# Two-layer mixer trunk with dense FFN and top-two mixture of experts

A Trainium2 kernel in Tile, and a series of changes to it. Each change is traced through the code, then its result is given.

The kernel keeps the residual `x` in SBUF, channels on partitions, and runs two layers: a mixer with cross-attention, mLSTM and RG-LRU branches, then a dense FFN in layer 0 and an eight-expert layer in layer 1. Most weights stream by DMA into the "raw" ring and are split into high and low F32R parts, and `passes` forms a product of split operands from three matmuls. PSUM is shared by two tags, "mm" and "ax", of four banks each, and Tile orders all engines by the dependencies on tiles. In `moe` up to 128 tokens per expert are gathered by selection matmuls, and experts 0 to 6 are added to `x` by `combine`. `tokens` transposes `x` into PSUM, `last` accumulates expert 7 onto it, `finish` normalises and stores, and a conditional `overflow` handles experts with more than 128 tokens.

## The inputs

The reference program's inputs, by name, type and shape:

~~~text
x: float32 [1, 256, 1024]
mem: float32 [1, 256, 1024]
norm_mix_g: float32 [2, 1024]
w_in: float32 [2, 1024, 8200]
conv_rg_w: float32 [2, 4, 1024]
conv_rg_b: float32 [2, 1024]
rg_w_a: float32 [2, 4, 256, 256]
rg_b_a: float32 [2, 1024]
rg_w_x: float32 [2, 4, 256, 256]
rg_b_x: float32 [2, 1024]
rg_lambda: float32 [2, 1024]
conv_ml_w: float32 [2, 4, 1024]
conv_ml_b: float32 [2, 1024]
ml_w_q: float32 [2, 4, 256, 256]
ml_w_k: float32 [2, 4, 256, 256]
ml_w_v: float32 [2, 4, 256, 256]
ml_b_i: float32 [2, 4]
ml_b_f: float32 [2, 4]
ml_norm_g: float32 [2, 1024]
mem_norm_g: float32 [2, 1024]
w_kv: float32 [2, 1024, 2048]
w_br_rg: float32 [2, 1024, 1024]
w_br_ml: float32 [2, 1024, 1024]
w_br_xa: float32 [2, 1024, 1024]
b_merge: float32 [2, 3072]
w_out: float32 [2, 1024, 1024]
norm_ffn_g: float32 [2, 1024]
ffn_w1: float32 [1, 1024, 3584]
ffn_w3: float32 [1, 1024, 3584]
ffn_w2: float32 [1, 3584, 1024]
router_w: float32 [1, 1024, 8]
router_b: float32 [1, 8]
moe_w1: float32 [1, 8, 1024, 3584]
moe_w3: float32 [1, 8, 1024, 3584]
moe_w2: float32 [1, 8, 3584, 1024]
final_norm_g: float32 [1024]
~~~

## The kernel

This version passes the check below. Parts that the changes do not touch are left out, as marked.

~~~python
from contextlib import ExitStack
import concourse.bass as bass
import concourse.tile as tile
from concourse import mybir
from concourse._compat import with_exitstack
F32 = mybir.dt.float32
F32R = mybir.dt.float32r
I32 = mybir.dt.int32
U32 = mybir.dt.uint32
AF = mybir.ActivationFunctionType
OP = mybir.AluOpType
AX = mybir.AxisListType
P = 128
T = 256
D = 1024
KB = D // P
L = 2
H = 4
HD = 256
FF = 3584
NF = FF // 512
NE = 8
EPS = 1e-6
BIG = 1.0e4
RAWS = 6
PARTS = 5
PAD = 128
WS_AT = (16, 48)
WM_AT = (0, 0)
EVERY = 3
AHEAD = ((1, 0, 0), (3, 0, 0), (1, 0, 1), (3, 0, 1), (2, 0, 0))
PER = 160
(V_NORM, V_RGW, V_RGB, V_BA, V_BX, V_LAM, V_MLW, V_MLB, V_MLG, V_MEMG, V_BM, V_FFN) = (
    0, 8, 40, 48, 56, 64, 72, 104, 112, 120, 128, 152)
V_FIN = L * PER
V_BI = V_FIN + 8
V_RB = V_BI + 8 * L
NV = V_RB + NE
C_ID, C_TS, C_TI, C_MB, C_IO = 0, 128, 256, 384, 512
NC_ = C_IO + T
S_Q, S_U, S_AX, S_AY, S_G, S_K, S_BR, S_OUT = 0, 2, 4, 6, 8, 14, 16, 22
@with_exitstack
def trunk(ctx, tc, xT, memT, vecs, consts, lin, linm, gif, bdw, rtw, f1, f3, f2, e1, e3, e2, fing, out):
    nc = tc.nc
    cp = ctx.enter_context(tc.tile_pool(name="cp", bufs=1))
    up = ctx.enter_context(tc.tile_pool(name="up", bufs=10))
    wp = ctx.enter_context(tc.tile_pool(name="wp", bufs=2))
    gp = ctx.enter_context(tc.tile_pool(name="gp", bufs=2))
    sp = ctx.enter_context(tc.tile_pool(name="sp", bufs=2))
    pp = ctx.enter_context(tc.tile_pool(name="pp", bufs=4, space=bass.MemoryType.PSUM))
    seq = [0]
    st = None
    def nm(s):
        seq[0] += 1
        return f"{s}{seq[0]}"
    def view(t, shape, at):
        size = 1
        for n in shape[1:]:
            size *= n
        t = t[:, at:at + size]
        n = [0, 0] + list(shape[2:])
        if len(shape) == 3:
            return t.rearrange("p (a b) -> p a b", b=n[2])
        if len(shape) == 4:
            return t.rearrange("p (a c b) -> p a c b", c=n[2], b=n[3])
        return t
    def unit(dt=F32, shape=(P, KB, T), name="u"):
        return up.tile(list(shape), dt, tag="u", name=nm(name))
    def bank(tag="mm"):
        return pp.tile([P, 512], F32, tag=tag, name=nm(tag))
    def small(shape, tag, dt=F32, bufs=2):
        return sp.tile(list(shape), dt, tag=tag, name=nm(tag), bufs=bufs)
    def scr(shape, dt=F32):
        return small(shape, "t2", dt, bufs=3)
    act = nc.scalar.activation
    dve = nc.vector
    stt = nc.vector.scalar_tensor_tensor
    vec = cp.tile([P, NV], F32, name="vec")
    con = cp.tile([P, NC_], F32, name="con")
    x = cp.tile([P, KB, T], F32, name="x")
    ident = con[:, C_ID:C_ID + P]
    ones = cp.tile([P, P], F32, name="ones")
    gfin = cp.tile([P, D], F32, name="gfin")
    def lcol(l, off, b):
        return vec[:, l * PER + off + b:l * PER + off + b + 1]
    def mm(o, lhsT, rhs, start, stop, **kw):
        nc.tensor.matmul(o, lhsT, rhs, start=start, stop=stop, **kw)
    def transpose(o, i):
        n = i.shape[0]
        nc.tensor.transpose(o, i, con[0:n, C_ID:C_ID + n])
    def passes(o, wh, wl, xh, xl, first, last, **kw):
        mm(o, wh, xh, first, False, **kw)
        mm(o, wh, xl, False, False, **kw)
        mm(o, wl, xh, False, last, **kw)
    def split(hi, lo, src):
        act(hi, src, AF.Copy)
        dve.tensor_sub(lo, src, hi.bitcast(F32))
    def wload(src):
        halves = []
        for hf in range(2):
            raw = wp.tile(list(src.shape)[1:], F32, tag="raw", name=nm("raw"), bufs=RAWS)
            nc.sync.dma_start(raw, src[hf])
            halves.append(raw)
        return halves
    def half(shape, tag, at):
        return view(wp.tile([P, 1024 + PAD], F32R, tag=tag, name=nm(tag), bufs=PARTS), shape, at)
    def wsplit(src, at):
        shape = list(src.shape)
        hi, lo = half(shape, "whi", at[0]), half(shape, "wlo", at[1])
        split(hi, lo, src)
        return hi, lo
    def gated(shape):
        return [gp.tile(list(shape), F32R, tag=tag, name=nm(tag), bufs=2) for tag in ("gh_", "gl_")]
    def ws_half(raw, xh, xl, ps):
        for h in range(2):
            wh, wl = wsplit(raw[:, h * 4:(h + 1) * 4], WS_AT)
            for j in range(2):
                for k in range(4):
                    kk = h * 4 + k
                    passes(ps[:, j * T:(j + 1) * T], wh[:, k, j * P:(j + 1) * P], wl[:, k, j * P:(j + 1) * P],
                           xh[:, kk], xl[:, kk], kk == 0 and j == 0, kk == KB - 1, skip_group_check=True)
    def ws_slab(src, xh, xl, done):
        raw = wload(src)
        for hf in range(2):
            ps = bank()
            ws_half(raw[hf], xh, xl, ps)
            done(hf * 2, ps)
    def wm_slab(src, xh, xl, done):
        raw = wload(src)
        pss = [bank(), bank()]
        for q in range(4):
            wh, wl = wsplit(raw[q // 2][:, (q % 2) * 2:(q % 2 + 1) * 2], WM_AT)
            for t in range(2):
                for k in range(2):
                    kk = q * 2 + k
                    passes(pss[t], xh[:, kk, t * P:(t + 1) * P], xl[:, kk, t * P:(t + 1) * P], wh[:, k], wl[:, k],
                           kk == 0, kk == KB - 1)
        for t in range(2):
            done(t, pss[t])
    def recip_sqrt(o, src, scale, shape):
        s = scr(shape)
        act(s, src, AF.Sqrt, bias=eps, scale=scale)
        dve.reciprocal(o, s)
    def rstd_of(src):
        sq = unit(name="sq")
        ps = bank("ax")
        for b in range(0, KB, 2):
            act(sq[:, b:b + 2], src[:, b:b + 2], AF.Square)
            dve.tensor_add(sq[:, b], sq[:, b], sq[:, b + 1])
            mm(ps[:, :T], ones, sq[:, b], b == 0, b == KB - 2)
        r = small((P, T), "rstd", bufs=1)
        recip_sqrt(r, ps[:, :T], 1.0 / D, (P, T))
        return r
    def norm_split(src, gcol):
        r = rstd_of(src)
        hi = unit(F32R, name="nh")
        lo = unit(F32R, name="nl")
        for b in range(KB):
            t = small((P, T), "nt", bufs=2)
            stt(t, src[:, b], gcol(b), r, op0=OP.mult, op1=OP.mult)
            split(hi[:, b], lo[:, b], t)
        return hi, lo
    def log1p(o, t, shape, tag):
        a = small(shape, tag + "a")
        s = small(shape, tag + "s")
        s2 = small(shape, tag + "q")
        dve.tensor_scalar_add(a, t, 2.0)
        dve.reciprocal(a, a)
        dve.tensor_mul(s, t, a)
        dve.tensor_mul(s2, s, s)
        dve.tensor_scalar_mul(a, s2, 1.0 / 17.0)
        for c in (15.0, 13.0, 11.0, 9.0, 7.0, 5.0, 3.0):
            stt(a, a, 1.0 / c, s2, op0=OP.add, op1=OP.mult)
        stt(o, a, 1.0, s, op0=OP.add, op1=OP.mult)
        dve.tensor_scalar_mul(o, o, 2.0)
    def mem_load(l):
        m = unit(name="mem")
        for b in range(0, KB, 4):
            nc.sync.dma_start(m[:, b:b + 4], memT[:, b:b + 4])
        return m
    def mem_split(l, m):
        mh = unit(F32R, name="memh")
        ml = unit(F32R, name="meml")
        sq = unit(name="sq")
        ps = bank("ax")
        for b in range(0, KB, 2):
            act(sq[:, b:b + 2], m[:, b:b + 2], AF.Square)
            for k in (b, b + 1):
                dve.tensor_scalar_mul(m[:, k], m[:, k], lcol(l, V_MEMG, k))
            split(mh[:, b:b + 2], ml[:, b:b + 2], m[:, b:b + 2])
            dve.tensor_add(sq[:, b], sq[:, b], sq[:, b + 1])
            mm(ps[:, :T], ones, sq[:, b], b == 0, b == KB - 2)
        r = small((P, T), "mrstd", bufs=1)
        recip_sqrt(r, ps[:, :T], 1.0 / D, (P, T))
        kT = unit(name="kT")
        v = unit(shape=(P, 2, D), name="v")
        rt = small((P, 2), "mrt", bufs=1)
        return mh, ml, r, rt, sq, kT, v
    def kv_slab(l, st, i):
        mh, ml, r, rt, sq, kT, v = st
        if i < 2:
            def done(b, ps):
                for j in range(2):
                    dve.tensor_mul(kT[:, i * 4 + b + j], ps[:, j * T:(j + 1) * T], r)
            ws_slab(lin[l, S_K + i], mh, ml, done)
            if i == 1:
                ps = bank("ax")
                for t in range(2):
                    for b in range(0, KB, 2):
                        mm(ps[:, t:t + 1], sq[:, b, t * P:(t + 1) * P], ones[:, 0:1], b == 0, b == KB - 2)
                recip_sqrt(rt, ps[:, 0:2], 1.0 / D, (P, 2))
        else:
            s = slice((i - 2) * 512, (i - 1) * 512)
            wm_slab(linm[l, i], mh, ml, lambda t, ps: act(v[:, t, s], ps, AF.Copy, scale=rt[:, t:t + 1]))
    def to_unit(dst, base):
        return lambda b, ps: act(dst[:, base + b:base + b + 2], ps.rearrange("p (b t) -> p b t", b=2), AF.Copy)
    def attention(l, kT, v, q, yh, yl):
        for h in range(H):
            ps = bank("ax")
            for t in range(2):
                for d in range(2):
                    mm(ps[:, t * T:(t + 1) * T], q[:, h * 2 + d, t * P:(t + 1) * P], kT[:, h * 2 + d], d == 0, d == 1)
            ps3 = ps.rearrange("p (t m) -> p t m", t=2)
            mx = small((P, 2), "amx")
# ... lines 225 to 246 left out
    def conv(dst, src, l, wo, bo):
        for b in range(KB):
            act(dst[:, b], src[:, b], AF.Identity, bias=lcol(l, bo, b), scale=lcol(l, wo + 24, b))
            for k in (2, 1, 0):
                s = 3 - k
                stt(dst[:, b, s:], src[:, b, :T - s], lcol(l, wo + 8 * k, b), dst[:, b, s:], op0=OP.mult, op1=OP.add)
    def bd_load(i, l):
        raw = wp.tile([P, 4, 2, 256], F32, tag="raw", name=nm("raw"), bufs=RAWS)
        nc.sync.dma_start(raw, bdw[l, i])
        return raw
    def pair(src):
        hi, lo = gated((P, 2, T))
        split(hi, lo, src)
        return hi, lo
    def bd_cm(w, g, s):
        ps = bank("ax")
        for j in range(2):
            c = slice(j * P, (j + 1) * P)
            for ib in range(2):
                passes(ps[:, j * T:(j + 1) * T], w[0][:, g, ib, c], w[1][:, g, ib, c], s[0][:, ib], s[1][:, ib],
                       ib == 0, ib == 1)
        return ps
    def bd_tm(ps, w, g, s, t, j):
        tk = slice(t * P, (t + 1) * P)
        for ib in range(2):
            passes(ps[:, j * 256:(j + 1) * 256], s[0][:, ib, tk], s[1][:, ib, tk], w[0][:, g, ib], w[1][:, g, ib],
                   ib == 0, ib == 1)
    def rg_a(l):
        lam = vec[:, l * PER + V_LAM:l * PER + V_LAM + 8]
        n = small((P, 8), "lmn")
        t = small((P, 8), "lmt")
        o = small((P, 8), "lmo")
        stt(n, lam, -1.0, lam, op0=OP.mult, op1=OP.max)
        act(t, n, AF.Exp, scale=-1.0)
        log1p(o, t, (P, 8), "lp")
        dve.tensor_scalar(n, lam, -1.0, 0.0, op0=OP.mult, op1=OP.max)
        dve.tensor_add(o, o, n)
        dve.tensor_scalar_mul(o, o, 8.0)
        return o
    def rglru(l, ax):
# ... lines 287 to 314 left out
        return xc
    def rg_out(l, xc, ay, yh, yl):
        for s in (slice(0, 4), slice(4, 8)):
            dve.tensor_mul(xc[:, s], xc[:, s], ay[:, s])
            split(yh[:, s], yl[:, s], xc[:, s])
    def mlstm(l, u, zps, o, yh, yl):
# ... lines 321 to 346 left out
        M = small((4, 256), "zM", bufs=1)
# ... lines 348 to 410 left out
        WT = []
        pden = bank("ax")
        for c in range(2):
# ... lines 414 to 417 left out
            E = scr((P, H, P))
# ... lines 419 to 470 left out
        for b in range(0, KB, 2):
# ... lines 472 to 475 left out
            for j in range(2):
                g = lcol(l, V_MLG, b + j)
                act(yh[:, b + j], ps[:, j * T:(j + 1) * T], AF.Copy, scale=g)
                stt(yl[:, b + j], ps[:, j * T:(j + 1) * T], g, yh[:, b + j].bitcast(F32), op0=OP.mult, op1=OP.subtract)
    def merge(l, br, hh, hl, yh, yl, mg, first):
        for s in range(2):
            rg = wload(lin[l, S_G + 2 * br + s])
            rb = wload(lin[l, S_BR + 2 * br + s])
            for hf in range(2):
                b = s * 4 + hf * 2
                pg = bank()
                ws_half(rg[hf], hh, hl, pg)
                sg = scr((P, 2, T))
                for j in range(2):
                    act(sg[:, j], pg[:, j * T:(j + 1) * T], AF.Sigmoid, bias=lcol(l, V_BM + 8 * br, b + j))
                pb = bank()
                ws_half(rb[hf], yh, yl, pb)
                pb3 = pb.rearrange("p (b t) -> p b t", b=2)
                if first:
                    dve.tensor_mul(mg[:, b:b + 2], sg, pb3)
                else:
                    dve.tensor_mul(sg, sg, pb3)
                    dve.tensor_add(mg[:, b:b + 2], mg[:, b:b + 2], sg)
    def mixer(l, kv, hh, hl, before, after):
        u = unit(name="mu")
        for s in range(2):
            ws_slab(lin[l, S_U + s], hh, hl, to_unit(u, 4 * s))
        gw = small((P, KB, 8), "gw", bufs=1)
        nc.scalar.dma_start(gw, gif[l])
        gh = half((P, KB, P), "whi", WS_AT[0])
        gl = half((P, KB, P), "wlo", WS_AT[1])
        nc.gpsimd.memset(gh.bitcast(F32), 0.0)
        nc.gpsimd.memset(gl.bitcast(F32), 0.0)
        split(gh[:, :, 0:8], gl[:, :, 0:8], gw)
        zps = bank("ax")
        for k in range(KB):
            passes(zps[:, :T], gh[:, k], gl[:, k], hh[:, k], hl[:, k], k == 0, k == KB - 1)
        zT = small((8, T), "zrw", bufs=1)
        dve.tensor_copy(zT, zps[0:8, :T])
        zps = bank("ax")
        for t in range(2):
            transpose(zps[:, t * 8:(t + 1) * 8], zT[:, t * P:(t + 1) * P])
        q = unit(name="q")
        for s in range(2):
            ws_slab(lin[l, S_Q + s], hh, hl, to_unit(q, 4 * s))
        xh = unit(F32R, name="xah")
        xl = unit(F32R, name="xal")
        attention(l, kv[0], kv[1], q, xh, xl)
        o = unit(shape=(P, 2, D), name="o")
        for s in range(2):
            wm_slab(linm[l, s], hh, hl, lambda t, ps: act(o[:, t, s * 512:(s + 1) * 512], ps, AF.Sigmoid))
        mh = unit(F32R, name="mlh")
        ml = unit(F32R, name="mll")
        mlstm(l, u, zps, o, mh, ml)
        ax = unit(name="ax")
        for s in range(2):
            ws_slab(lin[l, S_AX + s], hh, hl, to_unit(ax, 4 * s))
        xc = rglru(l, ax)
        ay = unit(name="ay")
        for s in range(2):
            ws_slab(lin[l, S_AY + s], hh, hl, lambda b, ps: act(
                ay[:, s * 4 + b:s * 4 + b + 2], ps.rearrange("p (b t) -> p b t", b=2), AF.Gelu_apprx_tanh))
        mg = unit(name="mg")
        merge(l, 2, hh, hl, xh, xl, mg, True)
        rh = unit(F32R, name="rgh")
        rl = unit(F32R, name="rgl")
        rg_out(l, xc, ay, rh, rl)
        merge(l, 1, hh, hl, mh, ml, mg, False)
        merge(l, 0, hh, hl, rh, rl, mg, False)
        if l == 0:
            nonlocal st
            st = mem_split(1, mem_load(1))
        gh_ = unit(F32R, name="mgh")
        gl_ = unit(F32R, name="mgl")
        for b in range(0, KB, 2):
            split(gh_[:, b:b + 2], gl_[:, b:b + 2], mg[:, b:b + 2])
        before(mg)
        raws = [wload(lin[l, S_OUT + s]) for s in range(2)]
        for b in range(0, KB, 2):
            ps = bank()
            ws_half(raws[b // 4][b % 4 // 2], gh_, gl_, ps)
            dve.tensor_add(x[:, b:b + 2], x[:, b:b + 2], ps.rearrange("p (b t) -> p b t", b=2))
            after(b)
    def ffn(l, hh, hl):
        ys = [bank("ax") for _ in range(4)]
        def second(c, gs):
            raw = wload(f2[c])
            for j in range(4):
                wh, wl = wsplit(raw[j // 2][:, j % 2], WS_AT)
                gh, gl = gs[j // 2]
                for d in range(KB):
                    o = ys[d // 2][:, (d % 2) * T:(d % 2 + 1) * T]
                    passes(o, wh[:, d * P:(d + 1) * P], wl[:, d * P:(d + 1) * P], gh[:, j % 2], gl[:, j % 2],
                           c == 0 and j == 0 and d % 2 == 0, c == NF - 1 and j == 3, skip_group_check=True)
# ... lines 570 to 591 left out
    def moe_in(l):
        rw = small((P, KB, NE), "gw", bufs=1)
        nc.scalar.dma_start(rw, rtw)
        for b in range(KB):
            dve.tensor_scalar_mul(rw[:, b], rw[:, b], lcol(l, V_FFN, b))
        ss = small((P, 2, 2), "mss", bufs=1)
        pl = bank()
        xt = [[bank("ax") for _ in range(2)] for _ in range(2)]
        def after(b0):
            for b in (b0, b0 + 1):
                for t in range(2):
                    tk = slice(t * P, (t + 1) * P)
                    transpose(xt[t][b // 4][:, (b % 4) * P:(b % 4 + 1) * P], x[:, b, tk])
                    mm(pl[:, t * NE:(t + 1) * NE], x[:, b, tk], rw[:, b], b == 0 and t == 0, b == KB - 1,
                       skip_group_check=True)
            if b0 % 4 == 2:
                for t in range(2):
                    jk = scr((P, 512))
                    act(jk, xt[t][b0 // 4], AF.Square, accum_out=ss[:, t, b0 // 4:b0 // 4 + 1])
        return pl, xt, ss, after
    def moe(l, pl, xt, ss):
# ... lines 613 to 615 left out
        def eload(w, e, c, every):
            if (w, e, c) in ahead:
                return ahead.pop((w, e, c))
            src = (e1, e2, e3)[w - 1][e, c]
            halves = []
            for hf in range(2):
                count[0] += 1
                shape = list(src.shape)[1:]
                if count[0] % every == 0:
                    raw = unit(shape=shape, name="rawu")
                else:
                    raw = wp.tile(shape, F32, tag="raw", name=nm("raw"), bufs=RAWS)
                nc.sync.dma_start(raw, src[hf])
                halves.append(raw)
            return halves
        for key in AHEAD:
            ahead[key] = eload(*key, 2)
        nc.scalar.dma_start(gfin, fing)
        dve.tensor_add(ss[:, :, 0], ss[:, :, 0], ss[:, :, 1])
        r = small((P, 2), "mr", bufs=1)
        recip_sqrt(r, ss[:, :, 0], 1.0 / D, (P, 2))
        lg = small((P, 2, NE), "lg", bufs=1)
        v8 = small((P, 2, 8), "v8", bufs=1)
        i8 = small((P, 2, 8), "i8", U32, bufs=1)
        fi = small((P, 2, 8), "fi", bufs=1)
        rb = vec[:, V_RB:V_RB + NE]
        for t in range(2):
            stt(lg[:, t], pl[:, t * NE:(t + 1) * NE], r[:, t:t + 1], rb, op0=OP.mult, op1=OP.add)
            dve.max(v8[:, t], lg[:, t])
            dve.max_index(i8[:, t], v8[:, t], lg[:, t])
        dve.tensor_copy(fi, i8)
        mask = small((P, 2, NE), "mk", bufs=1)
        ge = small((P, 2, NE), "ge", bufs=1)
        o1 = small((P, 2, NE), "o1", bufs=1)
        io = con[:, C_IO:C_IO + NE]
        for t in range(2):
            dve.tensor_scalar(mask[:, t], io, fi[:, t, 0:1], None, op0=OP.is_equal)
            dve.tensor_scalar(o1[:, t], io, fi[:, t, 1:2], None, op0=OP.is_equal)
        dve.tensor_add(mask, mask, o1)
        pc = bank()
        ts_ = con[:, C_TS:C_TS + P]
        mm(pc[:, 0:16], ts_, mask.rearrange("p t e -> p (t e)"), True, False, skip_group_check=True)
        mm(pc[:, 8:16], ones, mask[:, 0], False, True, skip_group_check=True)
        pm = small((P, 2, NE), "pm", bufs=1)
        stt(pm, pc[:, 0:16].rearrange("p (t e) -> p t e", t=2), 1.0, mask, op0=OP.add, op1=OP.mult)
        dve.tensor_scalar_add(pm, pm, -1.0)
        hth = unit(F32R, (P, 2, D), "hth")
        htl = unit(F32R, (P, 2, D), "htl")
        for t in range(2):
            for g in range(2):
                o = slice(g * 512, (g + 1) * 512)
                act(hth[:, t, o], xt[t][g], AF.Copy, scale=r[:, t:t + 1])
                stt(htl[:, t, o], xt[t][g], r[:, t:t + 1], hth[:, t, o].bitcast(F32), op0=OP.mult, op1=OP.subtract)
        gt = small((P, 2, 2), "gt", bufs=1)
        gd = small((P, 2, 1), "gd", bufs=1)
        dve.tensor_sub(gd, v8[:, :, 1:2], v8[:, :, 0:1])
        act(gt[:, :, 1:2], gd, AF.Exp)
        dve.tensor_scalar_add(gd, gt[:, :, 1:2], 1.0)
        dve.reciprocal(gt[:, :, 0:1], gd)
        dve.tensor_mul(gt[:, :, 1:2], gt[:, :, 1:2], gt[:, :, 0:1])
        for t in range(2):
            dve.tensor_sub(ge[:, t], mask[:, t], o1[:, t])
            dve.tensor_scalar_mul(ge[:, t], ge[:, t], gt[:, t, 0:1])
            stt(ge[:, t], o1[:, t], gt[:, t, 1:2], ge[:, t], op0=OP.mult, op1=OP.add)
        def select(sel, e, t, base):
            dve.tensor_scalar(sel, con[:, C_IO + base:C_IO + base + P], pm[:, t, e:e + 1], None, op0=OP.is_equal)
        def counts():
            pc = bank()
            for t in range(2):
                mm(pc[:, 0:8], ones, mask[:, t], t == 0, t == 1)
            cnt = small((P, 16), "cnt", bufs=1)
            cnti = small((P, 16), "cnti", I32, bufs=1)
            dve.tensor_copy(cnt[:, 0:8], pc[:, 0:8])
            dve.tensor_reduce(cnt[:, 8:9], cnt[:, 0:8], op=OP.max, axis=AX.X)
            dve.tensor_copy(cnti[:, 0:9], cnt[:, 0:9])
            return cnti
        def gather(pr):
            sel = scr((P, 2, 2, P), F32R)
            for t in range(2):
                for j in range(2):
                    select(sel[:, t, j], 2 * pr + j, t, 0)
            xh = unit(F32R, (P, KB, 256), "Xh")
            xl = unit(F32R, (P, KB, 256), "Xl")
            for b in range(0, KB, 2):
                ps = bank()
                for j in range(2):
                    o = ps[:, j * 256:(j + 1) * 256]
                    for n, src in enumerate((hth, htl)):
                        for t in range(2):
                            mm(o, src[:, t, (b + j) * P:(b + j + 1) * P], sel[:, t].rearrange("p e c -> p (e c)"),
                               n == 0 and t == 0, n == 1 and t == 1)
                for j in range(2):
                    o = ps[:, j * 256:(j + 1) * 256]
                    g = lcol(l, V_FFN, b + j)
                    act(xh[:, b + j], o, AF.Copy, scale=g)
                    stt(xl[:, b + j], o, g, xh[:, b + j].bitcast(F32), op0=OP.mult, op1=OP.subtract)
            return xh, xl, sel
        def scatter(pr, sel):
            sT = small((P, 2, T), "selT", F32R, bufs=1)
            gs = small((P, 2), "gs")
            ps = bank()
            pg = bank()
            for j in range(2):
                for t in range(2):
                    transpose(ps[:, j * T + t * P:j * T + (t + 1) * P], sel[:, t, j].bitcast(F32))
                for t in range(2):
                    mm(pg[:, j:j + 1], sel[:, t, j].bitcast(F32), ge[:, t, 2 * pr + j:2 * pr + j + 1], t == 0, t == 1)
            act(sT, ps.rearrange("p (e t) -> p e t", e=2), AF.Copy)
            dve.tensor_copy(gs, pg[:, 0:2])
            return sT, gs
        def wm(raw, xh, xl, cs, ps):
            for q in range(4):
                wh, wl = wsplit(raw[q // 2][:, (q % 2) * 2:(q % 2 + 1) * 2], WM_AT)
                for k in range(2):
                    kk = q * 2 + k
                    passes(ps, xh[:, kk, cs], xl[:, kk, cs], wh[:, k], wl[:, k], kk == 0, kk == KB - 1)
        def second(e, c, gT, ys, sc):
            raw = eload(2, e, c, EVERY)
            gh, gl = gT
            for j in range(4):
                wh, wl = wsplit(raw[j // 2][:, j % 2], WM_AT)
                for n in range(2):
                    passes(ys[n], gh[:, j], gl[:, j], wh[:, n * 512:(n + 1) * 512], wl[:, n * 512:(n + 1) * 512],
                           c == 0 and j == 0, c == NF - 1 and j == 3)
            if c == NF - 1:
                comb.append((e, ys, sc))
        def gated_split(e, ys, gs):
            yu = unit(F32R, (P, 2, 2, 512))
            yh, yl = yu[:, 0], yu[:, 1]
            g = gs[:, e % 2:e % 2 + 1]
            for n in range(2):
                act(yh[:, n], ys[n], AF.Copy, scale=g)
                stt(yl[:, n], ys[n], g, yh[:, n].bitcast(F32), op0=OP.mult, op1=OP.subtract)
            return yh, yl
        def combine(e, ys, sc):
            sT, gs = sc
            yh, yl = gated_split(e, ys, gs)
            for d in range(0, KB, 2):
                ps = bank()
                for j in range(2):
                    n, q = divmod(d + j, 4)
                    o = ps[:, j * T:(j + 1) * T]
                    mm(o, yl[:, n, q * P:(q + 1) * P], sT[:, e % 2], True, False)
                    mm(o, yh[:, n, q * P:(q + 1) * P], sT[:, e % 2], False, True)
                dve.tensor_add(x[:, d:d + 2], x[:, d:d + 2], ps.rearrange("p (b t) -> p b t", b=2))
        def tokens(t, tag):
            accs = [bank(tag), bank(tag)]
            for b in range(KB):
                mm(accs[b // 4][:, (b % 4) * P:(b % 4 + 1) * P], x[:, b, t * P:(t + 1) * P], ident, b % 4 == 0, False,
                   is_transpose=True, skip_group_check=True)
            return accs
        def last(e, ys, sc, accs):
            sT, gs = sc
            yh, yl = gated_split(e, ys, gs)
            for n in range(2):
                for y in (yh, yl):
                    for t in range(2):
                        mm(accs[t][n], sT[:, e % 2, t * P:(t + 1) * P], y[:, n], False, y is yl, skip_group_check=True)
        def finish(accs):
            fs = small((P, 2, 2), "mss", bufs=1)
            for n in range(2):
                for t in range(2):
                    jk = scr((P, 512))
                    act(jk, accs[t][n], AF.Square, accum_out=fs[:, t, n:n + 1])
            y = unit(shape=(P, 2, D), name="y")
            for t in range(2):
                fr = small((P, 1), "fr")
                dve.tensor_add(fr, fs[:, t, 0:1], fs[:, t, 1:2])
                recip_sqrt(fr, fr, 1.0 / D, (P, 1))
                for n in range(2):
                    o = slice(n * 512, (n + 1) * 512)
                    stt(y[:, t, o], accs[t][n], fr, gfin[:, o], op0=OP.mult, op1=OP.mult)
                    (nc.sync if n == 0 else nc.scalar).dma_start(out[t, :, o], y[:, t, o])
        pend = sc = None
        X = gather(0)
        for e in range(NE):
            if e % 2 == 0 and e:
                X = Xn
            xh, xl, sel = X
            cs = slice((e % 2) * P, (e % 2 + 1) * P)
            ys = None
            for c in range(NF):
                r1 = eload(1, e, c, EVERY)
                r3 = eload(3, e, c, EVERY)
                p1 = bank()
                wm(r1, xh, xl, cs, p1)
                s1 = scr((P, 512))
                act(s1, p1, AF.Silu)
                p3 = bank()
                wm(r3, xh, xl, cs, p3)
                dve.tensor_mul(s1, s1, p3)
                if pend is not None:
                    second(*pend)
                if c == 1 and comb:
                    combine(*comb.pop())
                if c == 0:
                    ys = [bank("ax"), bank("ax")]
                if c == 2 and e % 2 == 0:
                    sc = scatter(e // 2, sel)
                if c == 4 and e % 2 == 1 and e < NE - 1:
                    Xn = gather(e // 2 + 1)
                if c == 2 and e == 0:
                    cnti = counts()
                pt = bank()
                for j in range(4):
                    transpose(pt[:, j * P:(j + 1) * P], s1[:, j * P:(j + 1) * P])
                gh, gl = gated((P, 4, P))
                split(gh, gl, pt.rearrange("p (j c) -> p j c", j=4))
                pend = (e, c, (gh, gl), ys, sc)
                if e == NE - 1 and c == 3:
                    early = tokens(0, "ax")
        warm = small((P, 2), "warm", bufs=1)
        act(warm, s1[:, 0:2], AF.Sqrt, bias=eps, scale=0.0)
        second(*pend)
        accs = early, tokens(1, "mm")
        last(*comb.pop(), accs)
        finish(accs)
        def overflow(e):
            s2 = scr((P, 2, P), F32R)
            for t in range(2):
                select(s2[:, t], e, t, P)
            x2 = unit(shape=(P, KB, P))
            for b in range(0, KB, 4):
                ps = bank("ax")
                for j in range(4):
                    o = ps[:, j * P:(j + 1) * P]
                    for n, src in enumerate((hth, htl)):
                        for t in range(2):
                            mm(o, src[:, t, (b + j) * P:(b + j + 1) * P], s2[:, t], n == 0 and t == 0, n == 1 and t == 1)
                for j in range(4):
                    dve.tensor_scalar_mul(x2[:, b + j], ps[:, j * P:(j + 1) * P], lcol(l, V_FFN, b + j))
            s2T = scr((P, T))
            ps = bank("ax")
            for t in range(2):
                transpose(ps[:, t * P:(t + 1) * P], s2[:, t].bitcast(F32))
            for t in range(2):
                mm(ps[:, T:T + 1], s2[:, t].bitcast(F32), ge[:, t, e:e + 1], t == 0, t == 1)
            g2 = small((P, 1), "g2", bufs=1)
            dve.tensor_copy(s2T, ps[:, 0:T])
            dve.tensor_copy(g2, ps[:, T:T + 1])
            yo = unit(shape=(P, D))
            for c in range(NF):
                r1 = wload(e1[e, c])
                r3 = wload(e3[e, c])
                r2 = wload(e2[e, c])
                p1 = bank()
                p3 = bank()
                for raw, o in ((r1, p1), (r3, p3)):
                    for k in range(KB):
                        mm(o, x2[:, k], raw[k // 4][:, k % 4], k == 0, k == KB - 1)
                s1 = scr((P, 512))
                act(s1, p1, AF.Silu)
                dve.tensor_mul(s1, s1, p3)
                pt = bank("ax")
                for j in range(4):
                    transpose(pt[:, j * P:(j + 1) * P], s1[:, j * P:(j + 1) * P])
                gT = scr((P, 4, P))
                dve.tensor_copy(gT, pt.rearrange("p (j c) -> p j c", j=4))
                for n in range(2):
                    ps = bank("ax")
                    cols = slice(n * 512, (n + 1) * 512)
                    for j in range(4):
                        mm(ps, gT[:, j], r2[j // 2][:, j % 2, cols], j == 0, j == 3)
                    if c == 0:
                        dve.tensor_scalar_mul(yo[:, cols], ps, g2)
                    else:
                        stt(yo[:, cols], ps, g2, yo[:, cols], op0=OP.mult, op1=OP.add)
            for t in range(2):
                for n in range(2):
                    mm(accs[t][n], s2T[:, t * P:(t + 1) * P], yo[:, n * 512:(n + 1) * 512], False, True, skip_group_check=True)
        mx = nc.values_load(cnti[0:1, 8:9], min_val=0, max_val=T)
        with tc.If(mx > P):
            for e in range(NE):
                ce = nc.values_load(cnti[0:1, e:e + 1], min_val=0, max_val=T)
                with tc.If(ce > P):
                    overflow(e)
            finish(accs)
    eps = sp.tile([P, PAD], F32, name="eps", tag="eps", bufs=1)[:, 0:1]
    dve.memset(eps, EPS)
    dve.memset(ones, 1.0)
    nc.sync.dma_start(vec, vecs)
    m = mem_load(0)
    st = mem_split(0, m)
    kv_slab(0, st, 0)
    nc.sync.dma_start(x, xT)
    nc.sync.dma_start(con, consts)
    hh, hl = norm_split(x, lambda b: lcol(0, V_NORM, b))
    for i in range(1, 4):
        kv_slab(0, st, i)
    kv = st[5:]
    for l in range(L):
        if l == 1:
            hh, hl = norm_split(x, lambda b: lcol(l, V_NORM, b))
            kv_slab(1, st, 2)
            kv_slab(1, st, 3)
        if l == 0:
            mixer(l, kv, hh, hl, lambda mg: None, lambda b: None)
        else:
            hold = []
            def before(mg):
                warm = small((P, 2), "warm", bufs=1)
                act(warm, mg[:, 0, 0:2], AF.Sqrt, bias=eps, scale=0.0)
                hold.extend(moe_in(1))
            mixer(l, kv, hh, hl, before, lambda b: hold[3](b))
        if l == 0:
            hh, hl = norm_split(x, lambda b: lcol(0, V_FFN, b))
            kv_slab(1, st, 0)
            kv_slab(1, st, 1)
            ffn(0, hh, hl)
            kv = st[5:]
        else:
            moe(1, *hold[:3])
_SHAPE = (1, T, D)
def _lay(inputs):
    import numpy as np
    a = {k: np.asarray(v) for k, v in inputs.items()}
    f = np.float32
    def cm(m):
        return np.ascontiguousarray(m.T.reshape(KB, P, -1).transpose(1, 0, 2))
    def cols(v):
        return v.reshape(-1, P).T
    def ws(w):
        n = w.shape[1] // 512
        return w.reshape(KB, P, n, 2, 256).transpose(2, 3, 1, 0, 4)
    def wm(w):
        n = w.shape[1] // 512
        return w.reshape(2, 4, P, n, 512).transpose(3, 0, 2, 1, 4)
    def wd(w):
        n = w.shape[0] // 512
        return w.reshape(n, 2, 2, P, D).transpose(0, 1, 3, 2, 4)
    vs = []
    for l in range(L):
# ... lines 948 to 959 left out
    for l in range(L):
        w, kv = a["w_in"][l], a["w_kv"][l]
        lin.append(np.concatenate([ws(m) for m in (
            w[:, 4104:5128], w[:, 2048:3072], w[:, 0:1024], w[:, 1024:2048], w[:, 5128:8200], kv[:, :D],
            a["w_br_rg"][l], a["w_br_ml"][l], a["w_br_xa"][l], a["w_out"][l])], 0))
        linm.append(np.concatenate([wm(w[:, 3072:4096]), wm(kv[:, D:])], 0))
        gif.append(w[:, 4096:4104].reshape(KB, P, 8).transpose(1, 0, 2))
        bdw.append(np.stack([a[k][l].reshape(4, 2, P, 256).transpose(2, 0, 1, 3) for k in (
            "rg_w_a", "rg_w_x", "ml_w_q", "ml_w_k", "ml_w_v")]))
    c = np.ascontiguousarray
    return {
        "xT": cm(a["x"][0]), "memT": cm(a["mem"][0]), "vecs": vecs, "consts": c(consts), "lin": np.stack(lin),
        "linm": np.stack(linm), "gif": np.stack(gif), "bdw": np.stack(bdw),
        "rtw": c(a["router_w"][0].reshape(KB, P, NE).transpose(1, 0, 2)),
        "f1": c(ws(a["ffn_w1"][0])), "f3": c(ws(a["ffn_w3"][0])), "f2": c(wd(a["ffn_w2"][0])),
        "e1": np.stack([wm(m) for m in a["moe_w1"][0]]), "e3": np.stack([wm(m) for m in a["moe_w3"][0]]),
        "e2": np.stack([wd(m) for m in a["moe_w2"][0]]),
        "fing": c(np.broadcast_to(a["final_norm_g"][None], (P, D))),
    }
def kernel(**inputs):
    import numpy as np
    import concourse.bacc as bacc
    from concourse.bass_utils import run_bass_kernel_spmd
    arrays = _lay(inputs)
    nc = bacc.Bacc("TRN2", target_bir_lowering=False, num_devices=1, dynamic_dma_scratch_size=2048)
    args = [nc.dram_tensor(k, v.shape, mybir.dt.from_np(v.dtype), kind="ExternalInput").ap() for k, v in arrays.items()]
    args.append(nc.dram_tensor("out", (2, P, D), F32, kind="ExternalOutput").ap())
    with tile.TileContext(nc) as tc:
        trunk(tc, *args)
    r = run_bass_kernel_spmd(nc, [arrays], core_ids=[0])
    y = np.asarray(r.results[0]["out"])
    return y.reshape(_SHAPE)
~~~

## The check

Each version is built for the chip and then run in the instruction-level simulator with its race detector on. The run must end, and the outputs must be finite and agree with the reference within bounds. A version can fail by a data race (a PSUM bank conflict among them), a semaphore race, a deadlock, NaN or inf, wrong values, a read of memory that it has not written, or a refusal by the build. The simulator fills memory that was never written with NaN and refuses most reads of bytes that still belong to an earlier tile. Tile gives a tile its slot at its first write; tiles of one tag take their slots in the order in which the code first writes them, while other ready work may be reordered; a deadlock over slots is found when the kernel is built.

## Change 1, to the kernel above

~~~diff
--- before.py
+++ after.py
@@ -761,8 +761,7 @@
         def tokens(t, tag):
             accs = [bank(tag), bank(tag)]
             for b in range(KB):
-                mm(accs[b // 4][:, (b % 4) * P:(b % 4 + 1) * P], x[:, b, t * P:(t + 1) * P], ident, b % 4 == 0, False,
-                   is_transpose=True, skip_group_check=True)
+                transpose(accs[b // 4][:, (b % 4) * P:(b % 4 + 1) * P], x[:, b, t * P:(t + 1) * P])
             return accs
         def last(e, ys, sc, accs):
             sT, gs = sc
~~~

The change makes `tokens` call the `transpose` helper for each 128-column block instead of issuing `mm` with `is_transpose=True` and explicit start and stop flags. Two things are to be checked: whether all four column blocks of each bank in `accs` still have their written-bits set when the `start=False` matmuls of `last` arrive, and whether the identity slice taken by `transpose` matches `ident`.

`tokens` fills each bank of `accs` with four 128-column blocks, `b % 4` from 0 to 3, 512 fp32 in all. The helper `transpose` passes no start or stop flag, so each block goes out as its own group, opened by a first matmul. The Trainium skill's PSUM page says that a first matmul clears the written-bits of the whole 2 KiB bank on the quadrants it writes and leaves the data, and that an fp32 transpose sets the bits of its own columns. After block 3, blocks 0 to 2 hold `x` with clear bits; block 3 alone has them set.

For the identity, n = `i.shape[0]` = 128, so `con[0:n, C_ID:C_ID + n]` equals `ident`.

`last` then writes all 512 columns of `accs[t][n]` with start `False`. The `yh` matmul overwrites blocks 0 to 2 and adds to block 3; the `yl` matmul adds everywhere. Six of a token's eight blocks lose `x`. `finish` takes its mean square over those columns too, so the surviving blocks are scaled wrongly as well, and the output values are wrong.

Verdict: it gives wrong values.

Result: the version gave wrong values.

~~~text
output 0 (1, 256, 1024): relative error 1.002e+00 (under 2e-2 is asked for); farthest at (0, 136, 916): -8.902003288269043 for -4.3979811668396
~~~

## Change 2, to the kernel above

~~~diff
--- before.py
+++ after.py
@@ -866,23 +866,22 @@
                 s1 = scr((P, 512))
                 act(s1, p1, AF.Silu)
                 dve.tensor_mul(s1, s1, p3)
-                pt = bank("ax")
+                pt = bank()
                 for j in range(4):
                     transpose(pt[:, j * P:(j + 1) * P], s1[:, j * P:(j + 1) * P])
                 gT = scr((P, 4, P))
                 dve.tensor_copy(gT, pt.rearrange("p (j c) -> p j c", j=4))
-                for n in range(2):
-                    ps = bank("ax")
-                    cols = slice(n * 512, (n + 1) * 512)
-                    for j in range(4):
-                        mm(ps, gT[:, j], r2[j // 2][:, j % 2, cols], j == 0, j == 3)
-                    if c == 0:
-                        dve.tensor_scalar_mul(yo[:, cols], ps, g2)
-                    else:
-                        stt(yo[:, cols], ps, g2, yo[:, cols], op0=OP.mult, op1=OP.add)
-            for t in range(2):
-                for n in range(2):
-                    mm(accs[t][n], s2T[:, t * P:(t + 1) * P], yo[:, n * 512:(n + 1) * 512], False, True, skip_group_check=True)
+                for j in range(4):
+                    for n in range(2):
+                        mm(ys[n], gT[:, j], r2[j // 2][:, j % 2, n * 512:(n + 1) * 512], c == 0 and j == 0, c == NF - 1 and j == 3)
+            yo = unit(shape=(P, D))
+            for n in range(2):
+                dve.tensor_scalar_mul(yo[:, n * 512:(n + 1) * 512], ys[n], g2)
+            for d in range(0, KB, 2):
+                ps = bank()
+                for j in range(2):
+                    mm(ps[:, j * T:(j + 1) * T], yo[:, (d + j) * P:(d + j + 1) * P], s2T, True, True)
+                dve.tensor_add(x[:, d:d + 2], x[:, d:d + 2], ps.rearrange("p (b t) -> p b t", b=2))
         mx = nc.values_load(cnti[0:1, 8:9], min_val=0, max_val=T)
         with tc.If(mx > P):
             for e in range(NE):
~~~

The change makes `overflow` accumulate its second product in `ys`, take `pt` from the "mm" tag, and add the scattered result to `x` rather than to `accs`. Two things are to be checked: whether the "ax" tag has a free slot for each `bank("ax")` in `overflow` while `ys` and `early` are held, and whether the rows added to `x` reach what `finish(accs)` reads.

`overflow` assigns no `ys`, so its `mm(ys[n], ...)` uses the variable of `moe`, bound for e = 7 by `ys = [bank("ax"), bank("ax")]`. `bank` passes no `bufs`, so "ax" has the four slots of `pp`. Two hold this `ys`; two hold `early = tokens(0, "ax")`.

A slot returns after its tile's last access. For `ys` that access is now inside the conditional block, in the last `overflow`; for `early` it is the `finish(accs)` that closes `with tc.If(mx > P):`. The first `overflow` must write `ps = bank("ax")`, the bank that feeds `x2`, ahead of both. With 4 of 4 slots held, `ps` waits for `ys` or `early`, and those wait for instructions of the same block that come after `ps`. The circle is closed and the build finds a deadlock.

At the second place, `accs` received its copy of `x` in `tokens`, and `finish(accs)` takes the token values from those banks, not from `x`, so rows added to `x` afterwards are lost. That fault needs a run; the build stops before it.

Verdict: it deadlocks.

Result: the version deadlocked.

~~~text
DeadlockException: Deadlock detected!
Tile ax3606_20212 (needed by I-20207, BassTileConditionalBlock from kernel.py::889) is waiting for a slot of tag 'ax' of pool 'pp' (bufs=4); all of that tag's slots are held by ax3352_19155, ax3353_19156, ax3470_19633, ax3471_19634.
If the tiles on a line above must be live at the same time, raise bufs= for their tag or give some of them another tag.
  line 986, in kernel: with tile.TileContext(nc) as tc:
~~~

## Change 3, to the kernel above

~~~diff
--- before.py
+++ after.py
@@ -25,6 +25,7 @@
 RAWS = 6
 PARTS = 5
 PAD = 128
+WARM = 16
 WS_AT = (16, 48)
 WM_AT = (0, 0)
 EVERY = 3
@@ -175,19 +176,29 @@
         dve.tensor_scalar_mul(o, o, 2.0)
     def mem_load(l):
         m = unit(name="mem")
-        for b in range(0, KB, 4):
-            nc.sync.dma_start(m[:, b:b + 4], memT[:, b:b + 4])
+        for b in range(0, KB, 2):
+            (nc.scalar if b == 2 and l == 0 else nc.sync).dma_start(m[:, b:b + 2], memT[:, b:b + 2])
+            if b == 0 and l == 0:
+                first.append(wp.tile([P, KB, 256], F32, tag="raw", name=nm("raw"), bufs=RAWS))
+                nc.sync.dma_start(first[0][:, 0:4], lin[0, S_K][0][:, 0:4])
+        if l == 0:
+            nc.sync.dma_start(first[0][:, 4:8], lin[0, S_K][0][:, 4:8])
+            first.append(wp.tile([P, KB, 256], F32, tag="raw", name=nm("raw"), bufs=RAWS))
+            nc.sync.dma_start(first[1], lin[0, S_K][1])
         return m
     def mem_split(l, m):
         mh = unit(F32R, name="memh")
         ml = unit(F32R, name="meml")
         sq = unit(name="sq")
+        for k in range(KB):
+            g = lcol(l, V_MEMG, k)
+            act(mh[:, k], m[:, k], AF.Copy, scale=g)
+            stt(ml[:, k], m[:, k], g, mh[:, k].bitcast(F32), op0=OP.mult, op1=OP.subtract)
+        return mh, ml, sq
+    def mem_stats(l, m, mh, ml, sq):
         ps = bank("ax")
         for b in range(0, KB, 2):
             act(sq[:, b:b + 2], m[:, b:b + 2], AF.Square)
-            for k in (b, b + 1):
-                dve.tensor_scalar_mul(m[:, k], m[:, k], lcol(l, V_MEMG, k))
-            split(mh[:, b:b + 2], ml[:, b:b + 2], m[:, b:b + 2])
             dve.tensor_add(sq[:, b], sq[:, b], sq[:, b + 1])
             mm(ps[:, :T], ones, sq[:, b], b == 0, b == KB - 2)
         r = small((P, T), "mrstd", bufs=1)
@@ -196,13 +207,15 @@
         v = unit(shape=(P, 2, D), name="v")
         rt = small((P, 2), "mrt", bufs=1)
         return mh, ml, r, rt, sq, kT, v
+    def kv_done(st, i):
+        def done(b, ps):
+            for j in range(2):
+                dve.tensor_mul(st[5][:, i * 4 + b + j], ps[:, j * T:(j + 1) * T], st[2])
+        return done
     def kv_slab(l, st, i):
         mh, ml, r, rt, sq, kT, v = st
         if i < 2:
-            def done(b, ps):
-                for j in range(2):
-                    dve.tensor_mul(kT[:, i * 4 + b + j], ps[:, j * T:(j + 1) * T], r)
-            ws_slab(lin[l, S_K + i], mh, ml, done)
+            ws_slab(lin[l, S_K + i], mh, ml, kv_done(st, i))
             if i == 1:
                 ps = bank("ax")
                 for t in range(2):
@@ -544,7 +557,8 @@
         merge(l, 0, hh, hl, rh, rl, mg, False)
         if l == 0:
             nonlocal st
-            st = mem_split(1, mem_load(1))
+            m1 = mem_load(1)
+            st = mem_stats(1, m1, *mem_split(1, m1))
         gh_ = unit(F32R, name="mgh")
         gl_ = unit(F32R, name="mgl")
         for b in range(0, KB, 2):
@@ -729,6 +743,15 @@
                 for k in range(2):
                     kk = q * 2 + k
                     passes(ps, xh[:, kk, cs], xl[:, kk, cs], wh[:, k], wl[:, k], kk == 0, kk == KB - 1)
+        def second_by_half(e, c, gT, ys, sc):
+            raw = eload(2, e, c, EVERY)
+            gh, gl = gT
+            w = [wsplit(raw[j // 2][:, j % 2], WM_AT) for j in range(4)]
+            for n in range(2):
+                o = slice(n * 512, (n + 1) * 512)
+                for j in range(4):
+                    passes(ys[n], gh[:, j], gl[:, j], w[j][0][:, o], w[j][1][:, o], False, j == 3)
+            comb.append((e, ys, sc))
         def second(e, c, gT, ys, sc):
             raw = eload(2, e, c, EVERY)
             gh, gl = gT
@@ -785,7 +808,7 @@
                 for n in range(2):
                     o = slice(n * 512, (n + 1) * 512)
                     stt(y[:, t, o], accs[t][n], fr, gfin[:, o], op0=OP.mult, op1=OP.mult)
-                    (nc.sync if n == 0 else nc.scalar).dma_start(out[t, :, o], y[:, t, o])
+                    nc.sync.dma_start(out[t, :, o], y[:, t, o])
         pend = sc = None
         X = gather(0)
         for e in range(NE):
@@ -826,7 +849,7 @@
                     early = tokens(0, "ax")
         warm = small((P, 2), "warm", bufs=1)
         act(warm, s1[:, 0:2], AF.Sqrt, bias=eps, scale=0.0)
-        second(*pend)
+        second_by_half(*pend)
         accs = early, tokens(1, "mm")
         last(*comb.pop(), accs)
         finish(accs)
@@ -893,10 +916,19 @@
     eps = sp.tile([P, PAD], F32, name="eps", tag="eps", bufs=1)[:, 0:1]
     dve.memset(eps, EPS)
     dve.memset(ones, 1.0)
-    nc.sync.dma_start(vec, vecs)
+    nc.scalar.dma_start(vec, vecs)
+    first = []
     m = mem_load(0)
+    pw = bank("ax")
+    for _ in range(WARM):
+        mm(pw[:, 0:P], ones, ones, True, True)
     st = mem_split(0, m)
-    kv_slab(0, st, 0)
+    ps0 = [bank(), bank()]
+    ws_half(first[0], st[0], st[1], ps0[0])
+    st = mem_stats(0, m, *st)
+    ws_half(first[1], st[0], st[1], ps0[1])
+    kv_done(st, 0)(0, ps0[0])
+    kv_done(st, 0)(2, ps0[1])
     nc.sync.dma_start(x, xT)
     nc.sync.dma_start(con, consts)
     hh, hl = norm_split(x, lambda b: lcol(0, V_NORM, b))
@@ -914,7 +946,7 @@
             hold = []
             def before(mg):
                 warm = small((P, 2), "warm", bufs=1)
-                act(warm, mg[:, 0, 0:2], AF.Sqrt, bias=eps, scale=0.0)
+                act(warm, mg[:, KB - 1, 0:2], AF.Sqrt, bias=eps, scale=0.0)
                 hold.extend(moe_in(1))
             mixer(l, kv, hh, hl, before, lambda b: hold[3](b))
         if l == 0:
~~~

The change reorders the opening loads, splits the memory statistics into `mem_stats`, adds warm-up matmuls, and runs the last second product by halves in `second_by_half`. Two things are to be checked: whether the four `whi` and four `wlo` tiles held together in `second_by_half` fit within `PARTS`, and whether `ps0` is complete and scaled by the `r` of `mem_stats` when `kv_done` writes `kT`.

`second_by_half` calls `wsplit` four times before its matmuls, and each call takes one "whi" and one "wlo" tile. Both tags have `bufs=PARTS`, 5 slots, so the four held together fit. Their slots come from tiles of earlier slabs, released by matmuls that need nothing from this function. `pend` is (7, 6, ...) here, so start `False` equals the old `c == 0 and j == 0`, stop `j == 3` equals the old stop, and `ys[0]` and `ys[1]` are separate banks that each still receive j = 0 to 3 in order.

`first[0]` is filled by two DMAs, blocks 0:4 and 4:8, and `first[1]` by one. Each `ws_half` issues 2 × 2 × 4 × 3 = 48 matmuls into one bank of `ps0`. `mem_split` no longer scales `m` in place, so `mem_stats` squares the raw `m`, as the statistic requires, and returns `r` at index 2 and `kT` at index 5. `kv_done` reads those indices with `b` = 0 and 2, filling `kT` blocks 0 to 3. Its multiply reads `ps0` and `r`, and Tile orders it after the writers of both.

Verdict: it passes the check.

Result: the version passed the check.

## Change 4, on top of change 3

~~~diff
--- before.py
+++ after.py
@@ -662,9 +662,9 @@
         ge = small((P, 2, NE), "ge", bufs=1)
         o1 = small((P, 2, NE), "o1", bufs=1)
         io = con[:, C_IO:C_IO + NE]
-        for t in range(2):
-            dve.tensor_scalar(mask[:, t], io, fi[:, t, 0:1], None, op0=OP.is_equal)
-            dve.tensor_scalar(o1[:, t], io, fi[:, t, 1:2], None, op0=OP.is_equal)
+        ios = io[:, None, :].to_broadcast([P, 2, NE])
+        dve.tensor_tensor(mask, ios, fi[:, :, 0:1].to_broadcast([P, 2, NE]), op=OP.is_equal)
+        dve.tensor_tensor(o1, ios, fi[:, :, 1:2].to_broadcast([P, 2, NE]), op=OP.is_equal)
         dve.tensor_add(mask, mask, o1)
         pc = bank()
         ts_ = con[:, C_TS:C_TS + P]
@@ -675,22 +675,29 @@
         dve.tensor_scalar_add(pm, pm, -1.0)
         hth = unit(F32R, (P, 2, D), "hth")
         htl = unit(F32R, (P, 2, D), "htl")
-        for t in range(2):
-            for g in range(2):
+        for g in range(2):
+            for t in range(2):
                 o = slice(g * 512, (g + 1) * 512)
                 act(hth[:, t, o], xt[t][g], AF.Copy, scale=r[:, t:t + 1])
-                stt(htl[:, t, o], xt[t][g], r[:, t:t + 1], hth[:, t, o].bitcast(F32), op0=OP.mult, op1=OP.subtract)
-        gt = small((P, 2, 2), "gt", bufs=1)
-        gd = small((P, 2, 1), "gd", bufs=1)
-        dve.tensor_sub(gd, v8[:, :, 1:2], v8[:, :, 0:1])
-        act(gt[:, :, 1:2], gd, AF.Exp)
-        dve.tensor_scalar_add(gd, gt[:, :, 1:2], 1.0)
-        dve.reciprocal(gt[:, :, 0:1], gd)
-        dve.tensor_mul(gt[:, :, 1:2], gt[:, :, 1:2], gt[:, :, 0:1])
-        for t in range(2):
-            dve.tensor_sub(ge[:, t], mask[:, t], o1[:, t])
-            dve.tensor_scalar_mul(ge[:, t], ge[:, t], gt[:, t, 0:1])
-            stt(ge[:, t], o1[:, t], gt[:, t, 1:2], ge[:, t], op0=OP.mult, op1=OP.add)
+        def low_parts():
+            r2 = small((P, 2), "r2", bufs=1)
+            stt(r2, pm[:, :, 0], 0.0, r, op0=OP.mult, op1=OP.add)
+            for g in range(2):
+                for t in range(2):
+                    o = slice(g * 512, (g + 1) * 512)
+                    stt(htl[:, t, o], xt[t][g], r2[:, t:t + 1], hth[:, t, o].bitcast(F32), op0=OP.mult, op1=OP.subtract)
+        def gates():
+            gt = small((P, 2, 2), "gt", bufs=1)
+            gd = small((P, 2, 1), "gd", bufs=1)
+            dve.tensor_sub(gd, v8[:, :, 1:2], v8[:, :, 0:1])
+            act(gt[:, :, 1:2], gd, AF.Exp)
+            dve.tensor_scalar_add(gd, gt[:, :, 1:2], 1.0)
+            dve.reciprocal(gt[:, :, 0:1], gd)
+            dve.tensor_mul(gt[:, :, 1:2], gt[:, :, 1:2], gt[:, :, 0:1])
+            for t in range(2):
+                dve.tensor_sub(ge[:, t], mask[:, t], o1[:, t])
+                dve.tensor_scalar_mul(ge[:, t], ge[:, t], gt[:, t, 0:1])
+                stt(ge[:, t], o1[:, t], gt[:, t, 1:2], ge[:, t], op0=OP.mult, op1=OP.add)
         def select(sel, e, t, base):
             dve.tensor_scalar(sel, con[:, C_IO + base:C_IO + base + P], pm[:, t, e:e + 1], None, op0=OP.is_equal)
         def counts():
@@ -708,21 +715,25 @@
             for t in range(2):
                 for j in range(2):
                     select(sel[:, t, j], 2 * pr + j, t, 0)
+            if pr == 0:
+                low_parts()
+                gates()
             xh = unit(F32R, (P, KB, 256), "Xh")
             xl = unit(F32R, (P, KB, 256), "Xl")
-            for b in range(0, KB, 2):
-                ps = bank()
-                for j in range(2):
-                    o = ps[:, j * 256:(j + 1) * 256]
-                    for n, src in enumerate((hth, htl)):
+            step = 4 if pr == 0 else 1
+            for b0 in range(0, KB, 2 * step):
+                pss = [bank() for _ in range(step)]
+                for n, src in enumerate((hth, htl)):
+                    for b in range(b0, b0 + 2 * step):
+                        o = pss[(b - b0) // 2][:, (b % 2) * 256:(b % 2 + 1) * 256]
                         for t in range(2):
-                            mm(o, src[:, t, (b + j) * P:(b + j + 1) * P], sel[:, t].rearrange("p e c -> p (e c)"),
-                               n == 0 and t == 0, n == 1 and t == 1)
-                for j in range(2):
-                    o = ps[:, j * 256:(j + 1) * 256]
-                    g = lcol(l, V_FFN, b + j)
-                    act(xh[:, b + j], o, AF.Copy, scale=g)
-                    stt(xl[:, b + j], o, g, xh[:, b + j].bitcast(F32), op0=OP.mult, op1=OP.subtract)
+                            mm(o, src[:, t, b * P:(b + 1) * P], sel[:, t].rearrange("p e c -> p (e c)"),
+                               n == 0 and t == 0 and b % 2 == 0, n == 1 and t == 1, skip_group_check=True)
+                for b in range(b0, b0 + 2 * step):
+                    o = pss[(b - b0) // 2][:, (b % 2) * 256:(b % 2 + 1) * 256]
+                    g = lcol(l, V_FFN, b)
+                    act(xh[:, b], o, AF.Copy, scale=g)
+                    stt(xl[:, b], o, g, xh[:, b].bitcast(F32), op0=OP.mult, op1=OP.subtract)
             return xh, xl, sel
         def scatter(pr, sel):
             sT = small((P, 2, T), "selT", F32R, bufs=1)
~~~

The change builds `mask` and `o1` by broadcast compares, moves the `htl` and `ge` work into `low_parts` and `gates`, and makes `gather(0)` run all `hth` matmuls over four banks before those of `htl`. Two things are to be checked: whether four `pss` banks can hold "mm" slots at once, and whether each odd `b` starts on written-bits cleared by its even neighbour's start.

For `pr == 0`, `step` is 4, so the `b0` loop makes one trip with four banks, and "mm" has the four slots of `pp`. The earlier "mm" banks of the router do not block them: `pl` is last read for `lg`, `pc` is read for `pm`, and `pm` produces the `sel` that every `pss` matmul reads. All four banks are written from `hth` before any is read. The `htl` half needs `hth`, `sel`, `xt`, on tag "ax", and `r2`, which is `pm * 0 + r` = `r` since `pm` is finite. No `pss` bank waits for a later "mm" tile.

Each bank takes 8 matmuls: two sources, two `b`, two `t`. The single start is at even `b`, n = 0, t = 0. The Trainium skill's PSUM page says it clears the bits of the whole bank on all written quadrants, then sets those of columns 0 to 255. The odd neighbour's first matmul meets clear bits in columns 256 to 511 and overwrites; its t = 1 matmul adds. No start follows, so all four `htl` matmuls add to set bits, and both halves hold complete sums when `xh` and `xl` read them.

Verdict: it passes the check.

Result: the version passed the check.
